# A change to a kernel

A Trainium2 kernel in Tile. Each change is traced through the code before it is run; then its result is given, and at the end why.

## The inputs

From the reference program:

~~~python
D_MODEL = 1024
BATCH = 1
SEQ = 256
DEPTH = 2
CTX_LEN = 256
GRID_W = 64
N_MOD = 9
D_FF = 2816
EPS = 1e-6
A_HEADS = 4
A_HEAD_DIM = 128
A_WIDTH = A_HEADS * A_HEAD_DIM
MLSTM_CHUNK = 128
CONV_W = 3
B_GROUPS = 4
B_GROUP_DIM = 128
B_WIDTH = B_GROUPS * B_GROUP_DIM
SGU_CHUNK = 128
EVEN_IN = 4 * A_WIDTH + 4 * A_HEADS + 2 * B_WIDTH
EVEN_MIX = A_WIDTH + B_WIDTH
C_HEADS = 16
C_KV_HEADS = 4
C_GROUP = C_HEADS // C_KV_HEADS
C_HEAD_DIM = 64
WINDOW = 128
ATTN_BLOCK = 128
ODD_QKV = (C_HEADS + 2 * C_KV_HEADS) * C_HEAD_DIM
ROPE_BASE = 10000.0
N_EVEN = (DEPTH + 1) // 2
N_ODD = DEPTH // 2
kernel_name = 'hybrid_mlstm_sgu_swa_dit_block'
f32 = jnp.float32
_drawn_inputs = setup_inputs
def setup_inputs(seed: int = 0) -> dict:
    key = jax.random.key(seed)
    ks = jax.random.split(key, 20)
    D = D_MODEL
    def nrm(k, shape, scale):
        return jax.random.normal(k, shape, jnp.float32) * scale
    is_forget = jnp.array([0.0, 1.0, 0.0, 1.0], jnp.float32)[:, None]
    forget_lin = jnp.linspace(3.0, 6.0, A_HEADS, dtype=jnp.float32)[None, :]
    return {
        'x': nrm(ks[0], (BATCH, SEQ, D), 1.0),
        'c': nrm(ks[1], (BATCH, D), 1.0),
        'ctx': nrm(ks[2], (BATCH, CTX_LEN, D), 1.0),
        'c_ctx': nrm(ks[3], (D,), 1.0),
        'ada_w': nrm(ks[4], (DEPTH, D, N_MOD * D), 0.5 * D ** -0.5),
        'ada_b': nrm(ks[5], (DEPTH, N_MOD * D), 0.02),
        'ffn_w_in': nrm(ks[6], (DEPTH, 2, D, 2 * D_FF), D ** -0.5),
        'ffn_w_out': nrm(ks[7], (DEPTH, 2, D_FF, D), D_FF ** -0.5),
        'even_w_in': nrm(ks[8], (N_EVEN, D, EVEN_IN), D ** -0.5),
        'even_w_out': nrm(ks[9], (N_EVEN, EVEN_MIX, D), EVEN_MIX ** -0.5),
        'mlstm_conv': nrm(ks[10], (N_EVEN, CONV_W, 2 * A_WIDTH), CONV_W ** -0.5),
        'mlstm_gate_b': is_forget * forget_lin + nrm(ks[11], (N_EVEN, 4, A_HEADS), 0.1),
        'mlstm_norm': 1.0 + nrm(ks[12], (N_EVEN, A_HEADS, A_HEAD_DIM), 0.05),
        'sgu_norm': 1.0 + nrm(ks[13], (N_EVEN, B_WIDTH), 0.05),
        'sgu_ws': nrm(ks[14], (N_EVEN, B_GROUPS, SGU_CHUNK, SGU_CHUNK), SGU_CHUNK ** -0.5),
        'sgu_b': 1.0 + nrm(ks[15], (N_EVEN, B_GROUPS, SGU_CHUNK), 0.1),
        'odd_w_qkv': nrm(ks[16], (N_ODD, D, ODD_QKV), D ** -0.5),
        'odd_w_out': nrm(ks[17], (N_ODD, C_HEADS * C_HEAD_DIM, D), (C_HEADS * C_HEAD_DIM) ** -0.5),
        'attn_sink': nrm(ks[18], (N_ODD, C_HEADS), 0.5),
        'final_norm': 1.0 + nrm(ks[19], (D,), 0.05),
    }
def setup_inputs(seed=0):
    import zlib
    import numpy as np
    out = dict(_drawn_inputs(seed))
    spreads = {}
    factors = {'mlstm_norm': 8.0, 'sgu_norm': 7.518, 'sgu_b': 3.764, 'attn_sink': 40.877}
    for name, (base, spread) in spreads.items():
        noise = np.random.default_rng([zlib.crc32(name.encode()), seed]).standard_normal(out[name].shape)
        drawn = base * np.exp(spread * noise) if base else spread * noise
        out[name] = __import__('jax').numpy.asarray(drawn.astype(out[name].dtype))
    for name, factor in factors.items():
        out[name] = (out[name] * factor).astype(out[name].dtype)
    return out
~~~

## The kernel

This version passes the check below. Parts that the changes do not touch are left out, as marked.

~~~python
from contextlib import ExitStack
import numpy as np
import concourse.bass as bass
import concourse.tile as tile
from concourse import mybir
from concourse._compat import with_exitstack
F32 = mybir.dt.float32
F32R = mybir.dt.float32r
BF16 = mybir.dt.bfloat16
AF = mybir.ActivationFunctionType
ALU = mybir.AluOpType
AX = mybir.AxisListType
# ... lines 13 to 15 left out
EPS = 1e-6
KT = 8
# ... lines 18 to 34 left out
    def start(tag):
        units.extend(("st", tag, j) for j in range(4))
# ... lines 37 to 88 left out
ADA = make_ada()
def make_groups():
    items = []
    for n, (mode, pos, _, _, _, width) in enumerate(ADA):
        for p in range(width // 256):
            at = {"s": -10 + n, "t": pos + 3.5, "b": pos + 3.5}[mode]
            items.append((at, "a", (n, p)))
    for j in range(4):
        items.append((-9 + 2 * j + 0.5, "u", [j]))
    for i in range(4, len(UNITS), 2):
        items.append((i, "u", list(range(i, min(i + 2, len(UNITS))))))
    items.sort(key=lambda t: t[0])
    groups = []
    off = 0
    for _, k, v in items:
        cols = 2048 if k == "a" else sum(unit_cols(UNITS[i]) for i in v)
        groups.append((k, v, cols, off))
# ... lines 106 to 108 left out
NEXT = {t: INDEX["st", n, 0] + 3.5 if n else len(UNITS) for t, n in
        (("f00", "e"), ("f01", "f10"), ("f10", "o"), ("f11", None))}
LAST = [max(v) if k == "u" else ADA[v[0]][1] for k, v, _, _ in GROUPS]
C_ID, C_FOLD, C_N = 0, 128, 256
L_MF, L_MB, L_COS, L_SIN, L_SWP, L_N = 0, 128, 256, 512, 768, 896
S_C, S_AB, S_GB, S_CV, S_SB, S_SK, S_FN, S_N = 0, 16, 160, 161, 185, 189, 205, 213
M_WS, M_SG, M_MN, M_N = 0, 512, 1024, 1536
class Trunk:
    def __init__(self, ctx, tc, a):
        self.tc, self.nc, self.a, self.ctx = tc, tc.nc, a, ctx
        self.V, self.S, self.G, self.M = tc.nc.vector, tc.nc.scalar, tc.nc.gpsimd, tc.nc.tensor
        self.cp = ctx.enter_context(tc.tile_pool(name="cp", bufs=1))
        self.ring = ctx.enter_context(tc.tile_pool(name="ring", bufs=RING))
        self.tp = ctx.enter_context(tc.tile_pool(name="tp", bufs=5))
        self.pp = ctx.enter_context(tc.tile_pool(name="pp", bufs=8, space=PSUM))
        self.dma_ptr = 0
        self.left = [len(v) if k == "u" else 1 for k, v, _, _ in GROUPS]
        self.raw = {}
        self.slot = {}
        self.live = [0, 0]
# ... lines 129 to 131 left out
        for g, (k, v, _, _) in enumerate(GROUPS):
# ... lines 133 to 141 left out
        self.done_ptr = 0
        self.w = {}
        self.ada_ptr = 0
        self.folds = []
        self.posts = []
        self.ticks = 0
# ... lines 148 to 153 stand in the diff
        return self.tp.tile([128, cols], F32, tag="s", name=name, bufs=8)
    def bank(self, name="bank"):
        return self.pp.tile([128, 512], F32, tag="p", name=name)
    def pump(self):
        while self.dma_ptr < len(GROUPS):
            g = self.dma_ptr
# ... lines 160 to 169 left out
            t = pool.tile([128, 2048], F32, tag=tag, name=tag, bufs=n)
            src = self.a["w"][off:off + cols * 128].rearrange("(p c) -> p c", p=128)
            self.nc.sync.dma_start(t[:, :cols], src)
            self.raw[g] = t
            self.dma_ptr += 1
    def used(self, g):
        self.left[g] -= 1
        if not self.left[g]:
            self.raw.pop(g)
            self.live[self.slot.pop(g)] -= 1
        self.pump()
    def widen(self, tag):
        self.extra = self.xs.enter_context(self.tc.tile_pool(name="x" + tag, bufs=1))
        self.limit = NEXT[tag]
        self.pump()
    def narrow(self):
        if self.extra is None:
            return
        while self.live[1]:
# ... lines 189 to 192 left out
    def prep_lo(self):
        if self.half is None:
            return
        i, src, n, g = self.half
        self.half = None
        hi, lo = self.w[i]
        self.V.tensor_tensor(lo[:, :n], src, hi[:, :n].bitcast(F32), ALU.subtract)
        self.used(g)
    def prep(self):
# ... lines 202 to 210 left out
        src = self.raw[g][:, c:c + n]
        hi = self.ring.tile([128, 1024], F32R, tag="wh", name="wh")
        lo = self.ring.tile([128, 1024], F32R, tag="wl", name="wl")
        self.S.copy(hi[:, :n], src)
# ... lines 215 to 217 left out
        self.half = (i, src, n, g)
        return True
    def weight(self, u):
        i = INDEX[u]
        while self.prep_ptr <= i:
# ... lines 223 to 226 left out
    def done(self, u, ahead=True):
        i = INDEX[u]
        assert i == self.done_ptr, (u, i, self.done_ptr)
        self.w.pop(i)
        self.done_ptr += 1
        n = 0
        while ahead and self.prep_ptr < self.done_ptr + RING and n < 2 and self.prep():
            n += 1
    def tick(self):
        self.ticks += 1
        while self.folds and self.folds[0][0] + self.lag <= self.ticks:
# ... lines 238 to 241 left out
            if mode == "t" and pos < self.done_ptr:
                self.ada()
    def fill(self):
        if self.ada_ptr < len(ADA):
            mode, pos = ADA[self.ada_ptr][:2]
            if mode == "b" and pos == self.done_ptr:
# ... lines 248 to 258 stand in the diff
        _, _, l, j, c0, w = ADA[n]
        ps = self.bank("pada")
        for r in range(w // 256):
            g = self.where["a", n, r][0]
            while g not in self.raw:
                assert self.prep_ptr < self.done_ptr + RING and self.prep()
# ... lines 265 to 272 left out
        self.posts.append((l, j, c0, w, ps))
    def post(self):
        while self.posts and len(self.folds) < 2:
            l, j, c0, w, ps = self.posts.pop(0)
            t0 = self.tmp("ada0")
            self.S.copy(t0[:, 0:w], ps[:, 0:w])
            t1 = self.tp.tile([128, 512], F32, tag="ada1", name="ada1", bufs=2)
            self.V.transpose(t1[:, 0:w], t0[:, 0:w])
            self.folds.append((self.ticks, l, j, c0, w, t1))
    def settle(self):
        while self.posts or self.folds:
            self.post()
            self.fold()
    def fold(self, most=9):
        for _ in range(min(most, len(self.folds))):
            _, l, j, c0, w, t1 = self.folds.pop(0)
            ps = self.bank("pfold")
            self.M.matmul(ps[:, 0:w // 16], lhsT=self.C[:, C_FOLD:C_FOLD + 128],
                          rhs=t1[:, 0:w].rearrange("p (c s) -> p c s", s=32)[:, :, 0:2], start=True, stop=True)
            v = ps[:, 0:w // 16].rearrange("p (t q s) -> p q t s", q=4, s=2)
            mod = self.MOD[l, j]
            ks = slice(c0 // 128, (c0 + w) // 128)
            for q in range(4):
                r = slice(32 * q, 32 * q + 32)
                self.V.scalar_tensor_tensor(
                    mod[r, ks, :], v[r, q], 0.5 if j in (2, 8) else 1.0,
                    self.AB[r, l, j, ks].unsqueeze(2).to_broadcast([32, w // 128, 2]),
                    ALU.mult, ALU.add)
    def mm3(self, ps, wh, wl, xh, xl, start, stop):
        self.M.matmul(ps, lhsT=wh, rhs=xh, start=start, stop=False)
        self.M.matmul(ps, lhsT=wh, rhs=xl, start=False, stop=False)
        self.M.matmul(ps, lhsT=wl, rhs=xh, start=False, stop=stop)
    def unit(self, u, ps, lo, hi, kn=KT, src=None):
        wh, wl = self.weight(u)
        xh, xl = src or (self.NH, self.NL)
        for kt in range(kn):
            c = slice(128 * kt, 128 * kt + 128)
# ... lines 310 to 317 stand in the diff
            emit(*range(2 if first else KT))
            if first:
                for _ in range(2):
                    self.ada()
            self.post()
        for n, kt in enumerate(order):
            wh, wl = self.weight(("st", tag, n // 2))
            cs = [slice(512 * (n % 2) + 128 * i, 512 * (n % 2) + 128 * i + 128) for i in range(4)]
            for i, (lo, hi) in enumerate(spans):
                ps = pss[i][:, 0:hi - lo]
                if n:
                    self.mm3(ps, wh[:, cs[i]], wl[:, cs[i]], xh[:, kt, lo:hi], xl[:, kt, lo:hi], False, n == KT - 1)
                else:
                    self.M.matmul(ps, lhsT=wh[:, cs[i]], rhs=xh[:, kt, lo:hi], start=True, stop=False)
                    self.M.matmul(ps, lhsT=wl[:, cs[i]], rhs=xh[:, kt, lo:hi], start=False, stop=False)
                if mid and n:
                    mid(n, i)
            if n == 0:
                for i, (lo, hi) in enumerate(spans):
                    self.M.matmul(pss[i][:, 0:hi - lo], lhsT=wh[:, cs[i]], rhs=xl[:, kt, lo:hi], start=False, stop=False)
                    if mid:
# ... lines 339 to 347 stand in the diff
        self.SM = cp.tile([128, S_N], F32, name="SM")
        self.C = cp.tile([128, C_N], F32, name="C")
        self.H = cp.tile([128, KT, 512], F32, name="H")
        self.NH = cp.tile([128, KT, 512], F32R, name="NH")
        self.NL = cp.tile([128, KT, 512], F32R, name="NL")
        self.SS = cp.tile([128, 512], F32, name="SS")
        self.SC = cp.tile([128, KT, 32], F32, name="SC")
        self.ONE = cp.tile([128, 128], F32, name="ONE")
        self.NHF = cp.tile([128, 4], F32, name="NHF")
# ... lines 357 to 360 left out
        nc.sync.dma_start(self.SM, a["small"])
# ... lines 362 to 367 left out
        V.memset(self.NHF, -0.5)
        V.memset(self.SC, 0.0)
        S.activation(self.SC[:, :, 0:2], self.SM[:, S_C:S_C + 16].rearrange("p (k s) -> p k s", s=2), AF.Silu)
        self.AB = self.SM[:, S_AB:S_AB + 144].rearrange("p (l j t) -> p l j t", l=2, j=9)
        V.tensor_scalar(self.AB[:, :, 1::3, :], self.AB[:, :, 1::3, :], 1.0, None, ALU.add)
# ... lines 373 to 378 left out
    def masks(self):
        t = self.tmp("mk")
        self.G.dma_start(t[:, 0:256], self.a["late"][:, L_MF:L_MF + 256])
        self.G.tensor_copy(self.MKB, t[:, 0:256].rearrange("p (d s) -> p d s", d=2))
    def sumsq(self, m, c0):
        x = self.H[:, m, c0:512]
        t = self.SS if m == 0 else self.tmp("sq")
        self.S.activation(t[:, c0:512], x, AF.Square)
        self.SQ = t
    def sumsq_add(self, m, c0):
        if m > 1:
            self.V.tensor_tensor(self.SS[:, c0:512], self.SS[:, c0:512], self.SQ[:, c0:512], ALU.add)
    def rstd(self, c0):
        V, M = self.V, self.M
        t0 = c0 // 128
        self.settle()
        ms = self.small("ms")
        for src in (self.SS, self.SQ):
            if src is self.SQ:
                self.fill()
            ps = self.bank("pss")
            for t in range(t0, 4):
                M.matmul(ps[:, t:t + 1], lhsT=src[:, 128 * t:128 * t + 128], rhs=self.ONE[:, 0:1], start=True, stop=True)
            if src is self.SS:
                V.tensor_scalar(ms[:, t0:4], ps[:, t0:4], 1.0 / D, EPS, ALU.mult, ALU.add)
            else:
                V.scalar_tensor_tensor(ms[:, t0:4], ps[:, t0:4], 1.0 / D, ms[:, t0:4], ALU.mult, ALU.add)
        r = self.small("r")
        self.G.tensor_tensor(r[:, t0:4], ms[:, t0:4], self.NHF[:, t0:4], ALU.pow)
        self.fill()
        if not self.done_ptr:
            for _ in range(2):
# ... lines 411 to 417 left out
    def norm(self, l, js, jc, c0):
        R = self.rstd(c0)
        sh, sc = self.MOD[l, js], self.MOD[l, jc]
        V, S = self.V, self.S
        w = slice(c0, 512)
        def emit(*ks):
# ... lines 424 to 447 left out
    def ffn(self, l, i, c0, js, jc, jg):
        V, S = self.V, self.S
        gate = self.MOD[l, jg]
        emit = self.norm(l, js, jc, c0)
        self.lag = 1
        mid = None
        if (l, i) == (0, 0):
# ... lines 455 to 459 left out
            self.weight(("st", "f00", 0))
            def mid(kt, x):
                if kt % 2 == 0 and kt < 6 and x == 3:
                    self.fold()
                    self.weight(("st", "f00", kt // 2 + 1))
                    emit(kt + 2, kt + 3)
# ... lines 466 to 471 left out
        with self.tc.tile_pool(name=f"ffn{l}{i}", bufs=1) as fp:
# ... lines 473 to 475 left out
            ready = dict(zip(STARTS[tag][0], self.start(tag, emit, [(c0, 512)] * 4, mid=mid, first=mid is not None)))
            if mid:
                self.masks()
            def proj(u):
                if u in ready:
                    return ready[u]
                ps = self.bank()
# ... lines 483 to 487 left out
            for p, (fa, fb) in enumerate(PARTS):
                for f in range(fa, fb):
                    ug, uu = ("wi", l, i, 0, f), ("wi", l, i, 1, f)
                    pg = proj(ug)
                    sg = self.tmp("sg")
# ... lines 493 to 495 left out
                    hd = self.tmp("hd")
# ... lines 497 to 502 left out
                for m in range(8):
                    u = ("wo", l, i, p, m)
                    ps = self.bank()
                    self.unit(u, ps[:, 0:n], 0, n, kn=fb - fa, src=(HH, HL))
# ... lines 507 to 514 left out
    def even(self):
        nc, V, S, G, M = self.nc, self.V, self.S, self.G, self.M
        emit = self.norm(0, 3, 4, 0)
        self.narrow()
        self.lag = 3
        with self.tc.tile_pool(name="ev", bufs=1) as ep:
            MX = ep.tile([128, M_N], F32, name="MX")
            G.dma_start(MX, self.a["mix"])
# ... lines 523 to 529 stand in the diff
            COL = {k: ep.tile([128, 4, 36], F32, name="col" + k) for k in "AXWI"}
            DEC = ep.tile([128, 2, 4, 4], F32, name="DEC")
            CV = self.SM[:, S_CV:S_CV + 24].rearrange("p (i w) -> p i w", w=3)
# ... lines 533 to 539 stand in the diff
                for t, b in ((IG, 0), (Z, 64)):
                    S.activation(t[0:4], ps[b:b + 4], AF.Identity, bias=gb[b:b + 4])
                    src = ps[b + 32:b + 36].rearrange("p (s t) -> p s t", s=2)[:, :, ::-1]
                    S.activation(t[32:36].rearrange("p (s t) -> p s t", s=2), src, AF.Identity, bias=gb[b + 32:b + 36])
                return IG, Z
            def rows(IG, Z):
                r = slice(0, 36)
                st = {}
                def natural(dst, fn):
                    fn(dst[0:32], slice(0, 32), lambda x: x)
                    fn(dst[32:36].rearrange("p (s t) -> p s t", s=2)[:, :, ::-1], slice(32, 36),
                       lambda x: x.rearrange("p (s t) -> p s t", s=2))
                def chunked(dst, c, fn):
                    n = (c // 2) * 2 + 1 - c % 2
                    fn(dst[0:32, 128 * c:128 * c + 128], slice(0, 32), slice(128 * c, 128 * c + 128))
                    fn(dst[32:36, 128 * n:128 * n + 128][:, ::-1], slice(32, 36), slice(128 * c, 128 * c + 128))
                def scans():
                    e = self.tmp("re")
                    V.scalar_tensor_tensor(e[r], Z[r], -1.0, Z[r], ALU.mult, ALU.min)
                    S.activation(e[r], e[r], AF.Exp)
                    S.activation(e[r], e[r], AF.Ln, bias=self.ONE[r, 0:1])
                    V.scalar_tensor_tensor(Z[r], Z[r], 0.0, e[r], ALU.min, ALU.subtract)
                    b = ep.tile([128, 512], F32, tag="E", name="rb", bufs=2)
                    for c in range(4):
                        q = slice(128 * c, 128 * c + 128)
                        V.tensor_tensor_scan(b[r, q], self.ONE[r, 0:128], Z[r, q], 0.0, ALU.mult, ALU.add)
                    A = ep.tile([128, 512], F32, tag="E", name="rA", bufs=2)
                    V.tensor_tensor(A[r], IG[r], b[r], ALU.subtract)
                    u = ep.tile([128, 512], F32, tag="ktk", name="ru")
                    MP = self.small("MP")
                    DL = self.small("DL")
                    V.memset(MP[r, 0:1], 0.0)
                    for c in range(4):
                        q = slice(128 * c, 128 * c + 128)
                        last = slice(128 * c + 127, 128 * c + 128)
                        V.tensor_tensor_scan(u[r, q], self.ONE[r, 0:128], A[r, q], 0.0 if c == 0 else MP[r, c:c + 1], ALU.mult, ALU.max)
                        V.tensor_tensor(DL[r, c:c + 1], MP[r, c:c + 1], u[r, last], ALU.subtract)
                        if c < 3:
                            V.tensor_tensor(MP[r, c + 1:c + 2], b[r, last], u[r, last], ALU.add)
# ... lines 579 to 585 stand in the diff
                        last = slice(128 * c + 127, 128 * c + 128)
                        chunked(WA, c, lambda o, p, q: V.tensor_scalar(o, A[p, q], u[p, last], None, ALU.subtract))
                        chunked(IR, c, lambda o, p, q: V.tensor_scalar(o, u[p, q], -1.0, MP[p, c:c + 1], ALU.mult, ALU.add))
                    DR = self.small("DR", 32)
                    idv = self.ID[r, 0:64].rearrange("p (d x) -> p d x", d=2)[:, :, 0:4]
                    drv = DR[r].rearrange("p (d h c) -> p d h c", d=2, h=4)
                    for c in range(4):
                        V.tensor_scalar(drv[:, :, :, c], idv, st["DL"][r, c:c + 1], None, ALU.mult)
                    st.update(AN=AN, XM=XM, WA=WA, IR=IR, DR=DR)
                def columns():
                    for pair, fns in ((("AN", "XM"), ("A", "X")), (("WA", "IR"), ("W", "I"))):
                        ps = self.bank("pcol")
                        for n, k in enumerate(pair):
                            for c in range(4):
                                o = 144 * n + 36 * c
                                M.transpose(ps[:, o:o + 36], st[k][r, 128 * c:128 * c + 128], self.ID[r, 0:36])
                        if "W" in fns:
                            M.matmul(ps[:, 288:320], lhsT=self.ONE[r, 0:128], rhs=st["DR"][r, 0:32], start=True, stop=True)
                            S.activation(DEC, ps[:, 288:320].rearrange("p (d h c) -> p d h c", d=2, h=4), AF.Exp)
                        for n, k in enumerate(fns):
                            S.activation(COL[k], ps[:, 144 * n:144 * n + 144].rearrange("p (c x) -> p c x", c=4),
                                         AF.Copy if k == "A" else AF.Exp)
                    nat = self.tmp("nat")
                    u = st["u"]
                    natural(nat, lambda o, p, w: V.tensor_scalar(o, w(u[p]), -1.0, None, ALU.mult))
                    S.copy(NUH, nat[r])
                    V.tensor_tensor(NUL, nat[r], NUH.bitcast(F32), ALU.subtract)
# ... lines 613 to 633 stand in the diff
                        q = slice(128 * c, 128 * c + 128)
                        M.matmul(pS[:, q], lhsT=K[:, q], rhs=Q[:, q], start=True, stop=True)
                    for c in range(4):
                        q = slice(128 * c, 128 * c + 128)
                        M.transpose(pT[:, q], K[:, q], self.ID)
                    KTK = st["K"] = ep.tile([128, 512], F32, tag="ktk", name="ktk")
                    S.copy(KTK, pT)
                def weights():
                    kw = st["kw"] = ep.tile([128, 2, 3, 128], F32, tag="kw", name="kw")
                    for d in range(2):
                        r = 32 * d + h
                        OH = st["OH", d] = ep.tile([36, 128], F32R, tag="oh", name="oh", bufs=2)
                        V.tensor_scalar(OH, self.ONE[0:36], self.ID[0:36, r:r + 1], None, ALU.mult)
                        for p in range(3):
                            c = chunks[d][p]
                            V.tensor_scalar(kw[:, d, p], st["K"][:, 128 * c:128 * c + 128], COL["W"][:, c, r:r + 1], C0, ALU.mult, ALU.mult)
                def decay(d):
                    r = 32 * d + h
                    OH = st["OH", d]
                    pN = self.bank("pN")
                    M.matmul(pN, lhsT=OH, rhs=NUH, start=True, stop=False, skip_group_check=True)
                    M.matmul(pN, lhsT=OH, rhs=NUL, start=False, stop=False, skip_group_check=True)
                    M.matmul(pN, lhsT=self.IDB, rhs=self.MKB[:, d].unsqueeze(1).to_broadcast([128, 4, 128]), start=False, stop=True, skip_group_check=True)
                    pC = self.bank("pC")
                    for p in range(3):
                        M.matmul(pC[:, 129 * p:129 * p + 129], lhsT=st["kw"][:, d, p], rhs=V1[:, chunks[d][p], h], start=True, stop=True)
                    E = st["E", d] = ep.tile([128, 512], F32, tag="E", name="E", bufs=2)
                    for c in range(4):
                        q = slice(128 * c, 128 * c + 128)
                        S.activation(E[:, q], pN[:, q], AF.Exp, bias=COL["A"][:, c, r:r + 1])
                    CS = st["C", d] = ep.tile([128, 3, 129], F32, tag="CS", name="CS", bufs=2)
# ... lines 665 to 677 stand in the diff
                            c = chunk[p]
                            M.matmul(ps[:, 129 * n:129 * n + 129], lhsT=E[:, 128 * c:128 * c + 128], rhs=V1[:, c, h], start=True, stop=True)
                            if p:
                                M.matmul(pb[:, 129 * n:129 * n + 129], lhsT=Q[:, 128 * c:128 * c + 128], rhs=CS[:, p - 1], start=True, stop=True)
                        for n, p in enumerate(part):
# ... lines 683 to 742 stand in the diff
                    M.transpose(ps[:, 128 * i:128 * i + 128], src[:, 128 * i:128 * i + 128], self.ID)
                q = slice(128 * t, 128 * t + 128)
                pv = ps.rearrange("p (k t) -> p k t", k=4)
                S.copy(self.NH[:, k0:k0 + 4, q], pv)
                V.tensor_tensor(self.NL[:, k0:k0 + 4, q], pv, self.NH[:, k0:k0 + 4, q].bitcast(F32), ALU.subtract)
            def proj(u):
                ps = self.bank()
                self.unit(u, ps, 0, 512)
                return ps
            def token_major(c0, evac, order=(0, 1, 2, 3)):
                us = [("et", c0, j) for j in range(4)]
                for t in range(4):
                    ps = self.bank()
                    q = slice(128 * t, 128 * t + 128)
                    for n, j in enumerate(order):
                        wh, wl = self.weight(us[j])
                        for x in range(2):
                            k = 2 * j + x
                            c = slice(512 * x, 512 * x + 512)
# ... lines 762 to 766 left out
                        self.sub()
                    evac(t, ps)
                    if t == 3 and order[0]:
                        for u in us:
                            self.done(u)
                    self.tick()
            def nop():
# ... lines 774 to 783 stand in the diff
            head_len = {}
            self.bg.extend(head(0))
            for i in (5, 2, 6, 3, 7):
# ... lines 787 to 793 stand in the diff
                    self.bg.extend(st)
                self.done(("eqk", i))
                self.tick()
            self.bg.extend([lambda t=t: hnorm(t) for t in range(4)])
            token_major(2576, sgu_gate)
            token_major(2064, sgu_mix)
# ... lines 800 to 805 stand in the diff
                th = self.tmp("ot")
                S.activation(th, ps, AF.Tanh, scale=0.5)
                V.scalar_tensor_tensor(th, th, 1.0, MX[:, M_MN:M_MN + 512], ALU.add, ALU.mult)
                V.scalar_tensor_tensor(HA[:, t], HA[:, t], 0.5, th, ALU.mult, ALU.mult)
            token_major(1536, o_evac, (2, 3, 0, 1))
            gate = self.MOD[0, 5]
            pss = self.start("eo", None, [(0, 512)] * 4, mid=lambda n, i: to_feature(HA[:, 3], 3, 0) if n == i == 3 else None)
            for m in range(8):
                ps = pss[m] if m < 4 else proj(("eo", m))
# ... lines 815 to 821 left out
    def odd(self):
        nc, V, S, G, M = self.nc, self.V, self.S, self.G, self.M
        emit = self.norm(1, 3, 4, 0)
        self.narrow()
        self.lag = 2
        with self.tc.tile_pool(name="od", bufs=1) as op:
            TR = op.tile([128, 640], F32, name="TR")
            G.dma_start(TR, self.a["late"][:, L_COS:L_COS + 640])
            COS, SIN, SWP = TR[:, 0:256], TR[:, 256:512], TR[:, 512:640]
            KF = [op.tile([128, 512], F32, tag="P", name="KF", bufs=5) for _ in range(2)]
# ... lines 832 to 834 left out
            OH = op.tile([128, KT, 256], F32R, name="OH")
            OL = op.tile([128, KT, 256], F32R, name="OL")
            SK = self.SM[:, S_SK:S_SK + 16]
            NSK = op.tile([128, 16], F32, name="NSK")
            V.tensor_scalar(NSK, SK, -1.0, None, ALU.mult)
            Q, ST, PT, P = {}, {}, {}, {}
            def swap(raw):
                ps = self.bank("psw")
                M.matmul(ps[:, 0:256], lhsT=SWP, rhs=raw, start=True, stop=True)
                return ps
            def rope(raw, ps, out):
                t = self.tmp("rp")
                V.tensor_tensor(t[:, 0:256], raw, COS, ALU.mult)
                V.tensor_tensor(t[:, 256:512], ps[:, 0:256], SIN, ALU.mult)
                V.tensor_tensor(out, t[:, 0:256], t[:, 256:512], ALU.add)
            raws = {}
            def q_load(T, ps):
                t = raws[T] = op.tile([128, 256], F32, tag="qr", name="qr", bufs=2)
                S.copy(t, ps[:, 0:256])
            def q_rope(T):
                t = raws.pop(T)
                rope(t, swap(t), t)
                q = Q[T] = op.tile([128, 2, 256], F32R, tag="q", name="q", bufs=3)
# ... lines 858 to 864 left out
            pss = self.start("o", emit, [(0, 512), (0, 512), (256, 512), (256, 512)])
            S.copy(KF[0], pss[0])
            q_load(0, pss[2])
            S.copy(KF[1], pss[1])
# ... lines 869 to 889 left out
            def scores(T, half, t):
                g = 2 * (T // 4) + half
                if half == t == 0:
                    ST[T] = op.tile([128, 5, 4], F32, tag="st", name="st", bufs=3)
                i = 2 * half + t
                st = ST[T]
                b = slice(64 * half, 64 * half + 64)
                ps = self.bank("psc")
                q = slice(128 * t, 128 * t + 128)
                M.matmul(ps, lhsT=Q[T][b, 0, q], rhs=KH[b, g // 2, :], start=True, stop=False, skip_group_check=True)
                M.matmul(ps, lhsT=Q[T][b, 0, q], rhs=KL[b, g // 2, :], start=False, stop=False, skip_group_check=True)
                M.matmul(ps, lhsT=Q[T][b, 1, q], rhs=KH[b, g // 2, :], start=False, stop=False, skip_group_check=True)
# ... lines 902 to 904 left out
                V.tensor_reduce(st[:, 0, i:i + 1], ps, AX.X, ALU.max)
                V.tensor_scalar(st[:, 1, i:i + 1], st[:, 0, i:i + 1], -0.125, NSK[:, hd:hd + 1], ALU.mult, ALU.min)
                p = P[T, half, t] = op.tile([128, 512], F32, tag="P", name="P", bufs=5)
                S.activation(p, ps, AF.Exp, scale=0.125, bias=st[:, 1, i:i + 1], accum_out=st[:, 2, i:i + 1])
            def transposes(T, half, t):
                if t == 0:
                    PT[T, half] = op.tile([128, 4, 256], F32, tag="PT", name="PT", bufs=4)
                p = P.pop((T, half, t))
                ps = self.bank("ppt")
# ... lines 914 to 916 left out
                if half == t == 1:
                    st = ST[T]
                    for x in range(2):
                        hd = head_of(T, x)
                        S.activation(st[:, 3, 2 * x:2 * x + 2], st[:, 1, 2 * x:2 * x + 2], AF.Exp, bias=SK[:, hd:hd + 1])
                    V.tensor_tensor(st[:, 2], st[:, 2], st[:, 3], ALU.add)
                    V.reciprocal(st[:, 4], st[:, 2])
            def values(T):
                ps = self.bank("pov")
# ... lines 926 to 930 left out
                pr = self.bank("prs")
                for t in range(2):
                    for half in range(2):
                        i = 2 * half + t
                        M.matmul(pr[64 * half:64 * half + 64, 128 * t:128 * t + 128], lhsT=ST[T][:, 4, i:i + 1].to_broadcast([128, 64]),
                                 rhs=self.ID, start=True, stop=True)
                rb = self.tmp("rb")
                S.copy(rb[:, 0:256], pr[:, 0:256])
                V.tensor_tensor(rb[:, 256:512], ps[:, 0:256], rb[:, 0:256], ALU.mult)
                S.copy(OH[:, T], rb[:, 256:512])
                V.tensor_tensor(OL[:, T], rb[:, 256:512], OH[:, T].bitcast(F32), ALU.subtract)
                PT.pop((T, 0))
                PT.pop((T, 1))
                Q.pop(T)
# ... lines 945 to 950 stand in the diff
                    qp[T] = self.bank()
                wh, wl = self.weight(("oq", T))
                for kt in (2 * i, 2 * i + 1):
                    c = slice(128 * kt, 128 * kt + 128)
                    self.mm3(qp[T][:, 0:256], wh[:, c], wl[:, c], self.NH[:, kt, 256:512], self.NL[:, kt, 256:512], kt == 0, kt == KT - 1)
                if i == 3:
# ... lines 957 to 962 stand in the diff
                    scores(*items[n])
                if i == 0 and T < 7 and T + 1 >= 2:
                    q_rope(T + 1)
                if T < 6:
                    q_piece(T + 2, i)
                if n >= LAG:
# ... lines 969 to 977 stand in the diff
                else:
                    ps = self.bank()
                    self.unit(("oo", m), ps[:, 0:256], 0, 256, src=(OH, OL))
                    self.done(("oo", m))
                self.sumsq_add(m, 256)
# ... lines 983 to 986 left out
    def final(self):
        R = self.rstd(256)
        self.narrow()
        yv = self.a["y"].rearrange("(k p) t -> p k t", p=128)
        for m in range(KT):
            t = self.tmp("y")
            self.V.scalar_tensor_tensor(t[:, 0:256], R[:, 256:512], self.SM[:, S_FN + m:S_FN + m + 1], self.H[:, m, 256:512], ALU.mult, ALU.mult)
            (self.nc.sync if m % 2 else self.nc.scalar).dma_start(yv[:, m, :], t[:, 0:256])
    def run(self, stop=None):
        self.setup()
        for name, fn in (
# ... lines 998 to 1003 left out
        ):
            fn()
            if stop == name:
                hv = self.a["dbg"].rearrange("(k p) t -> p k t", p=128)
                self.nc.sync.dma_start(hv, self.H)
# ... lines 1009 to 1015 left out
def unit_block(u, w):
# ... lines 1017 to 1019 left out
    if k == "st":
# ... lines 1021 to 1023 left out
    if k == "wi":
        _, l, i, s, f = u
        m = w["ffn_w_in"][l, i][:, s * DFF + 128 * f:s * DFF + 128 * f + 128]
        return colblk(m, 8)
    if k == "wo":
        _, l, i, p, m = u
# ... lines 1030 to 1073 left out
def pack(w):
    flat = np.empty(WFLAT, np.float32)
    for k, v, cols, off in GROUPS:
# ... lines 1077 to 1084 left out
        else:
            _, _, l, j, c0, width = ADA[v[0]]
# ... lines 1087 to 1089 left out
    small = np.zeros((128, S_N), np.float32)
# ... lines 1091 to 1120 left out
~~~

## The check

Each version is built for the chip and then run in the instruction-level simulator with its race detector on. The run must end, and the outputs must be finite and agree with the reference within bounds. A version can fail by a data race, a semaphore race, a deadlock, NaN or inf, wrong values, a read of memory that it has not written, or a refusal by the build. The simulator fills memory that was never written with NaN and refuses most reads of bytes that still belong to an earlier tile. Tile gives a tile its slot at its first write; tiles of one tag take their slots in the order in which the code first writes them, while other ready work may be reordered; a deadlock over slots is found when the kernel is built.

## Change 1, to the kernel above

~~~diff
--- before.py
+++ after.py
@@ -148,6 +148,7 @@
         self.lag = 1
         self.bg = []
         self.subs = 0
+        self.soon = []
     def tmp(self, name, dt=F32, cols=512):
         return self.tp.tile([128, cols], dt, tag="t", name=name)
     def small(self, name, cols=4):
@@ -248,11 +249,21 @@
                 self.ada()
     def sub(self):
         self.subs += 1
+        while self.soon and self.soon[0][0] <= self.subs:
+            self.soon.pop(0)[1]()
         if self.subs % 2 == 0 and self.bg:
             self.bg.pop(0)()
+    def later(self, *fns):
+        for i, fn in enumerate(fns):
+            self.soon.append((self.subs + 1 + i, fn))
+        self.soon.sort(key=lambda t: t[0])
     def drain(self, keep=0):
         while len(self.bg) > keep:
             self.bg.pop(0)()
+            self.flush()
+    def flush(self):
+        while self.soon:
+            self.soon.pop(0)[1]()
     def ada(self):
         n = self.ada_ptr
         self.ada_ptr += 1
@@ -310,8 +321,12 @@
             self.mm3(ps, wh[:, c], wl[:, c], xh[:, kt, lo:hi], xl[:, kt, lo:hi], kt == 0, kt == kn - 1)
             if kt % 2:
                 self.sub()
-    def start(self, tag, emit, spans, src=None, mid=None, first=False):
+    def start(self, *args, **kw):
         pss = [self.bank() for _ in range(4)]
+        for _ in self.steps(pss, *args, **kw):
+            self.sub()
+        return pss
+    def steps(self, pss, tag, emit, spans, src=None, mid=None, first=False):
         order = STARTS[tag][1]
         xh, xl = src or (self.NH, self.NL)
         if emit:
@@ -339,9 +354,9 @@
                         mid(n, i)
             if n % 2:
                 self.done(("st", tag, n // 2), not first or n > 4)
+            yield
         while self.prep_ptr < self.done_ptr + RING - 1 and self.prep():
             pass
-        return pss
     def setup(self):
         nc, a, V, S = self.nc, self.a, self.V, self.S
         cp = self.cp
@@ -523,7 +538,6 @@
             V1 = ep.tile([128, 4, 4, 129], F32, name="V1")
             V.memset(V1[:, :, :, 128:129], 1.0)
             U = ep.tile([128, 4, 512], F32, name="U")
-            UG = ep.tile([128, 512], F32, name="UG")
             HA = ep.tile([128, 4, 512], F32, name="HA")
             NUH = ep.tile([36, 512], F32R, name="NUH")
             NUL = ep.tile([36, 512], F32R, name="NUL")
@@ -533,7 +547,8 @@
             C0 = 0.25 * 128.0 ** -0.5
             qk = {}
             def rows_load(ps):
-                IG, Z = self.tmp("IG"), self.tmp("Z")
+                IG = ep.tile([128, 512], F32, tag="NM", name="IG")
+                Z = ep.tile([128, 512], F32, tag="UG", name="Z")
                 gb = self.SM[:, S_GB:S_GB + 1]
                 G.memset(IG[0:36], 0.0)
                 G.memset(Z[0:36], 0.0)
@@ -579,7 +594,7 @@
                     st.update(b=b, A=A, u=u, MP=MP, DL=DL)
                 def forms():
                     b, A, u, MP = (st[k] for k in ("b", "A", "u", "MP"))
-                    AN, XM, WA, IR = (self.tmp(k) for k in ("AN", "XM", "WA", "IR"))
+                    AN, XM, WA, IR = (U[:, k] for k in range(4))
                     natural(AN, lambda o, p, w: V.tensor_copy(o, w(A[p])))
                     natural(XM, lambda o, p, w: V.scalar_tensor_tensor(o, w(u[p]), -1.0, w(b[p]), ALU.mult, ALU.subtract))
                     for c in range(4):
@@ -613,21 +628,25 @@
                 return [scans, forms, columns]
             def conv(i, ps):
                 y = self.tmp("cy")
+                ths = []
                 yv = y.rearrange("p (s t) -> p s t", s=2)
                 pv = ps.rearrange("p (s t) -> p s t", s=2)
                 S.activation(y, ps, AF.Identity, scale=CV[:, i, 1:2])
-                V.scalar_tensor_tensor(yv[:, :, 1:256], pv[:, :, 0:255], CV[:, i, 0:1], yv[:, :, 1:256], ALU.mult, ALU.add)
-                V.scalar_tensor_tensor(yv[:, :, 0:255], pv[:, :, 1:256], CV[:, i, 2:3], yv[:, :, 0:255], ALU.mult, ALU.add)
-                th = self.tmp("ct")
-                S.activation(th, y, AF.Tanh, scale=0.5)
-                t = ep.tile([128, 512], F32, tag="q" if i < 4 else "k", name="qk", bufs=3)
-                V.scalar_tensor_tensor(t, th, 1.0, y, ALU.add, ALU.mult)
-                qk[i] = t
+                def taps():
+                    V.scalar_tensor_tensor(yv[:, :, 1:256], pv[:, :, 0:255], CV[:, i, 0:1], yv[:, :, 1:256], ALU.mult, ALU.add)
+                    V.scalar_tensor_tensor(yv[:, :, 0:255], pv[:, :, 1:256], CV[:, i, 2:3], yv[:, :, 0:255], ALU.mult, ALU.add)
+                    ths.append(self.tmp("ct"))
+                    S.activation(ths[0], y, AF.Tanh, scale=0.5)
+                def silu():
+                    t = ep.tile([128, 512], F32, tag="q" if i < 4 else "k", name="qk", bufs=3)
+                    V.scalar_tensor_tensor(t, ths[0], 1.0, y, ALU.add, ALU.mult)
+                    qk[i] = t
+                return taps, silu
             def head(h):
-                Q, K = qk.pop(h), qk.pop(4 + h)
                 st = {}
                 chunks = ((0, 1, 2, 3), (1, 0, 3, 2))
                 def scores():
+                    Q, K = st["qk"] = qk.pop(h), qk.pop(4 + h)
                     pS = st["S"] = self.bank("pS")
                     pT = self.bank("pT")
                     for c in range(4):
@@ -665,13 +684,15 @@
                     V.tensor_copy(CS[:, 0], pC[:, 0:129])
                     for p in (1, 2):
                         V.scalar_tensor_tensor(CS[:, p], CS[:, p - 1], DEC[:, d, h, p:p + 1], pC[:, 129 * p:129 * p + 129], ALU.mult, ALU.add)
-                    V.scalar_tensor_tensor(E, st["S"], C0, E, ALU.mult, ALU.mult)
+                    self.later(lambda: V.scalar_tensor_tensor(E, st["S"], C0, E, ALU.mult, ALU.mult))
                 def output(d):
                     r = 32 * d + h
                     chunk = chunks[d]
                     E, CS = st["E", d], st["C", d]
                     NM = ep.tile([128, 4, 129], F32, tag="NM", name="NM")
-                    for ps_, part in ((0, (0, 1)), (1, (2, 3))):
+                    Q = st["qk"][0]
+                    adds = []
+                    for part in ((0, 1), (2, 3)):
                         ps = self.bank("pO")
                         pb = self.bank("pB")
                         for n, p in enumerate(part):
@@ -683,60 +704,73 @@
                             c = chunk[p]
                             if p:
                                 S.activation(NM[:, c], pb[:, 129 * n:129 * n + 129], AF.Copy, scale=COL["I"][:, c, r:r + 1])
-                                V.tensor_tensor(NM[:, c], NM[:, c], ps[:, 129 * n:129 * n + 129], ALU.add)
+                                adds.append((c, ps[:, 129 * n:129 * n + 129]))
                             else:
                                 S.copy(NM[:, c], ps[:, 0:129])
-                    dn = self.small("dn")
-                    den = NM[:, :, 128]
-                    V.scalar_tensor_tensor(dn, den, -1.0, den, ALU.mult, ALU.max)
-                    V.tensor_tensor(dn, dn, COL["X"][:, :, r], ALU.max)
-                    V.reciprocal(dn, dn)
-                    db = dn.unsqueeze(2).to_broadcast([128, 4, 128])
-                    ha = HA[:, :, 128 * h:128 * h + 128]
-                    if d == 0:
-                        V.tensor_tensor(ha, NM[:, :, 0:128], db, ALU.mult)
-                    else:
-                        V.tensor_tensor(NM[:, :, 0:128], NM[:, :, 0:128], db, ALU.mult)
-                        V.tensor_tensor(ha, ha, NM[:, :, 0:128], ALU.add)
+                    def finish():
+                        for c, x in adds:
+                            V.tensor_tensor(NM[:, c], NM[:, c], x, ALU.add)
+                        dn = self.small("dn")
+                        den = NM[:, :, 128]
+                        V.scalar_tensor_tensor(dn, den, -1.0, den, ALU.mult, ALU.max)
+                        V.tensor_tensor(dn, dn, COL["X"][:, :, r], ALU.max)
+                        V.reciprocal(dn, dn)
+                        db = dn.unsqueeze(2).to_broadcast([128, 4, 128])
+                        ha = HA[:, :, 128 * h:128 * h + 128]
+                        if d == 0:
+                            V.tensor_tensor(ha, NM[:, :, 0:128], db, ALU.mult)
+                        else:
+                            V.tensor_tensor(NM[:, :, 0:128], NM[:, :, 0:128], db, ALU.mult)
+                            V.tensor_tensor(ha, ha, NM[:, :, 0:128], ALU.add)
+                    self.later(finish)
                 return [scores, weights, lambda: decay(0), lambda: decay(1), lambda: output(0), lambda: output(1)]
             def hnorm(t):
                 sq = self.tmp("hsq")
+                ms, r = self.small("hms"), self.small("hr")
                 S.activation(sq, HA[:, t], AF.Square)
-                ms = self.small("hms")
-                V.tensor_reduce(ms, sq.rearrange("p (h d) -> p h d", h=4), AX.X, ALU.add)
-                V.tensor_scalar(ms, ms, 1.0 / 128, EPS, ALU.mult, ALU.add)
-                r = self.small("hr")
-                G.tensor_tensor(r, ms, self.NHF, ALU.pow)
-                hv = HA[:, t].rearrange("p (h d) -> p h d", h=4)
-                V.tensor_tensor(hv, hv, r.unsqueeze(2).to_broadcast([128, 4, 128]), ALU.mult)
+                def stats():
+                    V.tensor_reduce(ms, sq.rearrange("p (h d) -> p h d", h=4), AX.X, ALU.add)
+                    V.tensor_scalar(ms, ms, 1.0 / 128, EPS, ALU.mult, ALU.add)
+                    G.tensor_tensor(r, ms, self.NHF, ALU.pow)
+                def scale():
+                    hv = HA[:, t].rearrange("p (h d) -> p h d", h=4)
+                    V.tensor_tensor(hv, hv, r.unsqueeze(2).to_broadcast([128, 4, 128]), ALU.mult)
+                self.later(stats, scale)
             def gelu(ps, out):
-                s = self.tmp("gs")
+                s, xh = self.tmp("gs"), self.tmp("gx")
                 S.activation(s, ps, AF.Square)
-                V.tensor_scalar(s, s, 0.044715, 1.0, ALU.mult, ALU.add)
-                xh = self.tmp("gx")
                 S.activation(xh, ps, AF.Copy, scale=0.5)
-                V.tensor_tensor(s, s, xh, ALU.mult)
-                S.activation(s, s, AF.Tanh, scale=2.0 * 0.7978845608028654)
-                V.scalar_tensor_tensor(out, s, 1.0, xh, ALU.add, ALU.mult)
+                def inner():
+                    V.tensor_scalar(s, s, 0.044715, 1.0, ALU.mult, ALU.add)
+                    V.tensor_tensor(s, s, xh, ALU.mult)
+                    S.activation(s, s, AF.Tanh, scale=2.0 * 0.7978845608028654)
+                return inner, lambda: V.scalar_tensor_tensor(out, s, 1.0, xh, ALU.add, ALU.mult)
             def sgu_gate(t, ps):
                 g = U[:, t]
-                gelu(ps, g)
-                sq = self.tmp("vsq")
-                ms = self.small("vms")
-                S.activation(sq, g, AF.Square, accum_out=ms[:, 0:1])
-                V.tensor_scalar(ms[:, 0:1], ms[:, 0:1], 1.0 / 512, EPS, ALU.mult, ALU.add)
-                r = self.small("vr")
-                G.tensor_tensor(r[:, 0:1], ms[:, 0:1], self.NHF[:, 0:1], ALU.pow)
-                V.scalar_tensor_tensor(g, g, r[:, 0:1], MX[:, M_SG:M_SG + 512], ALU.mult, ALU.mult)
+                inner, outer = gelu(ps, g)
+                ms, r = self.small("vms"), self.small("vr")
+                def square():
+                    outer()
+                    S.activation(self.tmp("vsq"), g, AF.Square, accum_out=ms[:, 0:1])
+                def stats():
+                    V.tensor_scalar(ms[:, 0:1], ms[:, 0:1], 1.0 / 512, EPS, ALU.mult, ALU.add)
+                    G.tensor_tensor(r[:, 0:1], ms[:, 0:1], self.NHF[:, 0:1], ALU.pow)
+                def scale():
+                    V.scalar_tensor_tensor(g, g, r[:, 0:1], MX[:, M_SG:M_SG + 512], ALU.mult, ALU.mult)
+                self.later(inner, square, stats, scale)
             def sgu_mix(t, ps):
                 pm = self.bank("psgu")
                 for i in range(4):
                     q = slice(128 * i, 128 * i + 128)
                     M.matmul(pm[:, q], lhsT=MX[:, M_WS + 128 * i:M_WS + 128 * i + 128], rhs=U[:, t, q], start=True, stop=True)
-                gelu(ps, UG)
-                for i in range(4):
-                    q = slice(128 * i, 128 * i + 128)
-                    V.scalar_tensor_tensor(U[:, t, q], pm[:, q], self.SM[:, S_SB + i:S_SB + i + 1], UG[:, q], ALU.add, ALU.mult)
+                UG = ep.tile([128, 512], F32, tag="UG", name="UG")
+                inner, outer = gelu(ps, UG)
+                def join():
+                    outer()
+                    for i in range(4):
+                        q = slice(128 * i, 128 * i + 128)
+                        V.scalar_tensor_tensor(U[:, t, q], pm[:, q], self.SM[:, S_SB + i:S_SB + i + 1], UG[:, q], ALU.add, ALU.mult)
+                self.later(inner, join)
             def to_feature(src, t, k0):
                 ps = self.bank("ptf")
                 for i in range(4):
@@ -774,10 +808,11 @@
                 pass
             pss = self.start("e", emit, [(0, 512)] * 4)
             gates = rows_load(pss[0])
-            for i, ps in ((0, pss[1]), (4, pss[2]), (1, pss[3])):
-                conv(i, ps)
+            stages = [conv(i, pss[n]) for n, i in ((1, 0), (2, 4), (3, 1))]
+            (t0, s0), (t4, s4), (t1, s1) = stages
+            self.later(t0, t4, s0, t1, s4, s1)
             scans, forms, columns = rows(*gates)
-            self.bg.extend([scans, nop, nop, forms, nop, nop, columns])
+            self.bg.extend([scans, nop, nop, forms, nop, nop, nop, columns])
             def v_evac(t, ps):
                 S.copy(V1[:, t, :, 0:128], ps.rearrange("p (h d) -> p h d", h=4))
             token_major(1024, v_evac)
@@ -787,7 +822,7 @@
                 ps = proj(("eqk", i))
                 if i == 3:
                     self.drain(head_len[1])
-                conv(i, ps)
+                self.later(*conv(i, ps))
                 if i >= 4:
                     st = head(i - 4)
                     head_len[i - 4] = len(st)
@@ -800,6 +835,7 @@
             def o_evac(t, ps):
                 if t == 0:
                     self.drain()
+                    self.flush()
                 if t:
                     to_feature(HA[:, t - 1], t - 1, 0)
                 to_feature(U[:, t], t, 4)
@@ -945,6 +981,7 @@
                 ST.pop(T)
             items = [(T, half, t) for T in range(8) for half in range(2) for t in range(2)]
             LAG = 3
+            EARLY = (27, 28, 29, 30, 32, 34)
             qp = {}
             def q_piece(T, i):
                 if i == 0:
@@ -957,6 +994,8 @@
                     q_load(T, qp.pop(T))
                     self.done(("oq", T))
                     self.tick()
+            pss = [self.bank() for _ in range(4)]
+            early = self.steps(pss, "oo", None, [(0, 256)] * 4, src=(OH, OL))
             for n in range(len(items) + LAG):
                 T, i = n // 4, n % 4
                 if n < len(items):
@@ -969,9 +1008,12 @@
                     transposes(*items[n - LAG])
                 if i == 3 and T > 0:
                     values(T - 1)
+                if n in EARLY:
+                    next(early)
             values(7)
+            for _ in early:
+                pass
             gate = self.MOD[1, 5]
-            pss = self.start("oo", None, [(0, 256)] * 4, src=(OH, OL))
             for m in range(8):
                 if m < 4:
                     ps = pss[m]
~~~

### Trace

1. Hunks in order.
- `__init__`: list `self.soon`.
- `sub`, `later`, `drain`, `flush`: Python lists that fix emission order only.
- `start` becomes a wrapper over generator `steps`, with one `sub()` per trip.
- `even`: `UG` tile removed. `IG` moves to tag "NM", and `Z` and later `UG` to tag "UG". `AN, XM, WA, IR` become `U[:, k]`.
- `conv`: split into `taps, silu`; `ps`, `cy` and `ct` live longer.
- `head`: `qk.pop` moves into `scores`; the E multiply and `finish` are deferred.
- `hnorm`, `gelu`, `sgu_gate`, `sgu_mix`: deferred pieces.
- Driver: six conv stages through `later`, one more `nop`, a flush in `o_evac`.
- `odd`: "oo" starts inside the loop at `EARLY`, holding four PSUM banks.

2. Sub counting. `unit` calls `sub` on odd kt: 4 per 8-tile unit. `token_major` calls it once per j: 16 in all. `start` now adds 8. In `ffn`, each "wo" size recurs for 8 m, so the printed calls keep the count even. Call it 0 after `start("e")`; bg is empty before that, so the new subs there do nothing.

3. First conv group. `later(t0, t4, s0, t1, s4, s1)` places these at 1..6. bg runs `scans` at 2, `forms` at 8, `columns` at 16. Does tag "t" (5 slots) lock up? cy0, cy4, cy1 are written first, ct0 at 1, ct4 at 2: five live. Then `scans` writes `re`, a sixth, which needs cy0 or ct0 released by s0, emitted at 3. s0 reads ct0 and y0 and writes a tile of tag "q"; it needs nothing of `re`, and no "t" first write stands between. As ready work it may go ahead of the blocked write, and two slots return. ct1 at 4 follows `re`: cy4, ct4, cy1, re, ct1, five. This closes without a cycle.

4. PSUM in that stretch. pss[0] is read by `rows_load`; the other three banks wait for t0, t4, t1 (last at 4). `token_major(1024)` takes one bank per t and evacuates at once. Eight banks suffice, and taps ask for no new bank.

5. Scratch in U. Who writes the bytes that `columns` transposes? `natural` writes rows 0:32 and 32:36 of AN and XM, and `chunked` fills all four chunks of WA and IR; the reads are `st[k][r, ...]` with r 0:36. The rest of U stays unread. `sgu_gate` writes U only after 40, `columns` runs at 16, and Tile tracks the tile. `IG` and `Z` have their last reads in `scans`; their successors NM and UG first write at 26 and 58. Covered.

6. qk availability. After 16, head(0): `scores` 18, `weights` 20. i=5: taps 21, silu 22 (k5). i=2: decay0 at 22, multiply 23, decay1 at 24. conv2 at 25, 26, beside multiply1 at 25 and output0 at 26. finish 27, output1 28. conv6 and finish at 29; silu6 at 30, then `scores` of head 1, which needs qk[1] (sub 6) and qk[5] (22). `weights` is at 32.

7. Drain at i=3. bg holds 4 items of head 1 and 6 of head 2; `drain(6)` pops four with a flush each. Can a pop overtake a pending finish and write the single NM slot? At 32 soon is empty, so no. decay0 flushes its multiply, decay1 likewise, output0 flushes finish before output1 asks for NM. Then silu3 comes at 34: the fourth "q" tile needs q0 free, last read by output1 of head 0 at 28. silu7 at 38 takes a "k" slot freed after `scores` of head 0.

8. scores(2) at 34 has qk[2] (26) and qk[6] (30). Head 3's output1 is at 56 and finish at 57; `hnorm(0)` is at 58. HA is complete then.

9. E multiply before output? A decay(d) multiply falls one sub later; output(d) is two bg pops (four subs) later, or has a flush between in a drain. The lambda holds its own `E` and `st`. Right product, right order. E has two slots, each freed by its head's outputs.

10. SGU. `sgu_gate(3)` at 52: inner 53, square 54, stats 55, scale 56. `sgu_mix(0)` at evac 56 reads U[:, 0], scaled at 44; `sgu_mix(3)` at 68 reads U[:, 3], scaled at 56. Its join is at 70, ahead of `o_evac(0)` at 72, which also flushes. Joins run in order, so each UG is read before the next is written. `gelu` reads `ps` at once; only `pm` stays until join. At most gs, gx, hsq, and one more "t" tile overlap. No cycle.

11. hnorm(3) at 64 gets stats 65 and scale 66, before HA is read in `token_major(1536)`. `hms` and `hr` first write in stats. VectorE and GpSimd operands there stay in SBUF, and `pow` on GpSimd touches no PSUM, which the Trainium skill's PSUM page forbids it.

12. Early "oo". n=27 is T=6, i=3, and `values(5)` precedes `next(early)`, so OH tiles 0..5 are emitted. Steps run at 27, 28, 29, 30, then 32 and 34 after `values(6)` at 31; the last two follow `values(7)`. In ascending order, the first six trips read tiles 0..5. The table `STARTS["oo"]` is left out; no printed line puts tile 6 or 7 early.

13. Unit order. `q_piece` finishes ("oq", 7) at n=23, so the assertion in `done` meets "oo" next, as before. Ticks also end there, and `steps` with emit None issues no ada work.

14. Banks. From 27, four are held; `q_rope(7)` ended at 24. psc, ppt, pov, prs share four, each consumed by work that needs no pss result. Does interleaving spoil accumulation? Per the Trainium skill's PSUM page, a `first_mm` clears only its own bank and quadrants, and each pss has its own bank with `start=True` only at n=0. The partial sums stand.

15. Space: `UG` is removed and returns as a tag of the same 2 KiB; NM already existed at 516 columns. No growth.

16. Weighing: no fault emerges. The riskiest access is `re` as sixth "t" tile, closed by s0 needing only ct0, y0 and a "q" slot. Next is the NM slot at the drain, closed by soon being empty at 32. The unseen "oo" order is the residual risk. A pass is expected.

Verdict before the run: it passes the check (chance of passing: 85 in 100).

### Result

The version deadlocked.

~~~text
DeadlockException: Deadlock detected!
Tile raw_3196 (needed by I-3197, InstDMACopy from kernel.py::173) is waiting for a slot of tag 'raw' (without tag= or offset=, a tile's tag is its name) of pool 'ring' (bufs=4); all of that tag's slots are held by raw_2761, raw_2794, raw_2937, raw_2995.
Tile re_3032 (needed by I-3033, InstTensorScalarPtr from kernel.py::573) is waiting for a slot of tag 't' of pool 'tp' (bufs=5); all of that tag's slots are held by ct_3020, ct_3030, cy_3005, cy_3007, cy_3009.
If the tiles on a line above must be live at the same time, raise bufs= for their tag or give some of them another tag.
  line 1159, in kernel: with tile.TileContext(nc) as tc:
~~~

## Trying a fix

Step 3 counts the slots rightly but wrongly lets `s0` pass the blocked write. The second line of the message is the root: `re_3032` needs tag 't', whose five slots hold three `cy` and two `ct` tiles. `later` puts `t0`, `t4` and `s0` at subs 1, 2 and 3, while `self.bg.extend([scans, ...` emits `scans` at 2. Both `re`'s first write and `s0` are VectorE work, and `s0`, whose last reads free a `cy` and a `ct`, comes later. VectorE likely stops at `re`, so the `raw` wait follows, since `prep_lo` also subtracts there. Deferring `silu` set this off. `scans` must follow `s0`; moving one `nop` before it supplies that without more space or a shift of `forms` and `columns`. Other printed "t" first writes find slots released by earlier code.

~~~diff
--- before.py
+++ after.py
@@ -813,5 +813,5 @@
             self.later(t0, t4, s0, t1, s4, s1)
             scans, forms, columns = rows(*gates)
-            self.bg.extend([scans, nop, nop, forms, nop, nop, nop, columns])
+            self.bg.extend([nop, scans, nop, forms, nop, nop, nop, columns])
             def v_evac(t, ps):
                 S.copy(V1[:, t, :, 0:128], ps.rearrange("p (h d) -> p h d", h=4))
~~~

Now `s0` at 3 releases cy0 and ct0 before `t1` and `scans` at 4. Live then are cy4, cy1, ct4, ct1 and `re`: five, each slot's release standing earlier in the code. `forms` stays at 8 and `columns` at 16, so the head schedule and its banks do not move. Holding IG and Z two subs longer meets no successor before 26. Remaining risks are the unseen `tick` lines, the "oo" order and a hidden later fault. Chance of passing: 84 in 100.

The patched version passed the check.

The run confirms that emitting `scans` after `s0` removes the deadlock in the check; the patched version was not run on a chip. It cures the fault, emitting `scans` two subs later and leaving one `nop` instead of two between it and `forms`. That VectorE stops at `re` stays an inference. "`scans` must follow `s0`" is too strong: with a slot outside tag "t", `re` could still come first.

## Why change 1 failed

A request for a slot is safe when the last use that frees the slot is emitted before it. A release emitted later on the same engine cannot be counted on where that engine's written order is kept, as `tc.manual_schedule()` keeps it in this kernel's left-out code. The rule comes from that fixed order and from the build's search for deadlocks over slots.

In the passing kernel each `conv` emitted its last reader of `cy` and `ct` before the next `conv` began.

On a chip. The build stops while the instructions are being ordered, so no program exists and nothing reaches a chip.

The trace in hindsight. Step 3 closed with "As ready work it may go ahead of the blocked write, and two slots return." That assumed `s0` would be lifted over an earlier Vector instruction. `tc.manual_schedule()` does not permit this, so "may be reordered" could not close the step.

The printed code gave the order: `bg` emits `scans` at sub 2, `soon` emits `s0` at sub 3, and both `s0` and the first instruction of `scans` are on `V`. In the patched version the release is emitted before the request, and no lifting is needed.

Step 3's later tally, with `re` and ct1 making five, depended on the same assumption. Step 16 repeated it by naming this access the riskiest and closing it with `s0` needing only ct0, y0 and a "q" slot, so its "no fault emerges" was false too. Step 10's "No cycle" for the SGU part of tag "t" was not reached in the failing build; the patched version's pass agrees with it.

To carry over. When a change delays the last readers of pooled tiles, list the tag's first writes in emission order. A release emitted before the request that needs it is safe. One emitted later needs a proof that nothing holds it behind the blocked first write; do not rely on a later instruction of the same engine being moved ahead of that write.
